# A change to a kernel

A Trainium2 kernel in raw Bass for eight cores. Each change is traced through the code before it is run; then its result is given, and at the end why.

## The inputs

From the reference program:

~~~python
D_MODEL = 1024
BATCH = 1
SEQ = 512
DEPTH = 1
DEC_BATCH = 1
DEC_SEQ = 32
PAST_LEN = 512
CHUNK = 64
EPS = 1e-6
GLA_HEADS = 4
GLA_DK = 128
GLA_DV = 256
GLA_RANK = 16
GLA_TAU = 16.0
SWA_HEADS = 16
SWA_KV_HEADS = 2
SWA_HD = 64
SWA_GROUP = SWA_HEADS // SWA_KV_HEADS
WINDOW = 128
WIN_CHUNKS = WINDOW // CHUNK
D_FF = 2816
GLA_QK_W = GLA_HEADS * GLA_DK
GLA_V_W = GLA_HEADS * GLA_DV
SWA_Q_W = SWA_HEADS * SWA_HD
SWA_KV_W = SWA_KV_HEADS * SWA_HD
SPLITS = (GLA_QK_W, GLA_QK_W, GLA_V_W, GLA_V_W, GLA_RANK,
          SWA_Q_W, SWA_KV_W, SWA_KV_W, D_MODEL, D_MODEL)
IN_W = sum(SPLITS)
kernel_name = "hybrid_gla_swa_macaron_stream_step"
_drawn_inputs = setup_inputs
def setup_inputs(seed: int = 0) -> dict:
    key = jax.random.key(seed)
    ks = jax.random.split(key, 24)
    f32 = jnp.float32
    def nrm(k, shape, scale):
        return jax.random.normal(k, shape, f32) * scale
    L = DEPTH
    return {
        "x_prompt": nrm(ks[0], (BATCH, SEQ, D_MODEL), 1.0),
        "x_sample": nrm(ks[1], (DEC_BATCH, DEC_SEQ, D_MODEL), 1.0),
        "state_gla": nrm(ks[2], (L, DEC_BATCH, GLA_HEADS, GLA_DK, GLA_DV), 1.0),
        "cache_swa_k": nrm(ks[3], (L, DEC_BATCH, WINDOW, SWA_KV_HEADS, SWA_HD), 1.0),
        "cache_swa_v": nrm(ks[4], (L, DEC_BATCH, WINDOW, SWA_KV_HEADS, SWA_HD), 1.0),
        "norm_ffn1": 1.0 + nrm(ks[5], (L, D_MODEL), 0.02),
        "w_ffn1_in": nrm(ks[6], (L, D_MODEL, 2 * D_FF), D_MODEL ** -0.5),
        "w_ffn1_out": nrm(ks[7], (L, D_FF, D_MODEL), D_FF ** -0.5),
        "norm_mix": 1.0 + nrm(ks[8], (L, D_MODEL), 0.02),
        "w_in": nrm(ks[9], (L, D_MODEL, IN_W), D_MODEL ** -0.5),
        "w_gla_gate_up": nrm(ks[10], (L, GLA_RANK, GLA_QK_W), GLA_RANK ** -0.5),
        "b_gla_gate": nrm(ks[11], (L, GLA_QK_W), 0.1),
        "gla_norm": 1.0 + nrm(ks[12], (L, GLA_DV), 0.02),
        "swa_sinks": nrm(ks[13], (L, SWA_HEADS), 0.5),
        "w_branch_gla": nrm(ks[14], (L, GLA_V_W, D_MODEL), GLA_V_W ** -0.5),
        "w_branch_swa": nrm(ks[15], (L, SWA_Q_W, D_MODEL), SWA_Q_W ** -0.5),
        "w_out": nrm(ks[16], (L, D_MODEL, D_MODEL), D_MODEL ** -0.5),
        "norm_ffn2": 1.0 + nrm(ks[17], (L, D_MODEL), 0.02),
        "w_ffn2_in": nrm(ks[18], (L, D_MODEL, 2 * D_FF), D_MODEL ** -0.5),
        "w_ffn2_out": nrm(ks[19], (L, D_FF, D_MODEL), D_FF ** -0.5),
        "norm_final": 1.0 + nrm(ks[20], (D_MODEL,), 0.02),
    }
def setup_inputs(seed=0):
    import zlib
    import numpy as np
    out = dict(_drawn_inputs(seed))
    spreads = {}
    factors = {'norm_ffn1': 4.602,
     'gla_norm': 53.244,
     'swa_sinks': 200.0,
     'norm_ffn2': 20.745,
     'norm_final': 25.809,
     'w_branch_swa': 20.127}
    for name, (base, spread) in spreads.items():
        noise = np.random.default_rng([zlib.crc32(name.encode()), seed]).standard_normal(out[name].shape)
        drawn = base * np.exp(spread * noise) if base else spread * noise
        out[name] = __import__('jax').numpy.asarray(drawn.astype(out[name].dtype))
    for name, factor in factors.items():
        out[name] = (out[name] * factor).astype(out[name].dtype)
    return out
~~~

## The kernel

This version passes the check below. Parts that the changes do not touch are left out, as marked.

~~~python
from contextlib import ExitStack
import concourse.bass as bass
from concourse import mybir
import numpy as np
ALU = mybir.AluOpType
ACT = mybir.ActivationFunctionType
F32 = mybir.dt.float32
F32R = mybir.dt.float32r
AX_X = mybir.AxisListType.X
NCORES = 8
P = 128
D = 1024
KD = D // P
NP, NS = 512, 32
T = NP
OWN = NP // NCORES
PRE = T - OWN
NO = OWN + NS
DFF = 2816
KF = DFF // P
EPS = 1e-6
GH, GDK, GDV, GRANK = 4, 128, 256, 16
GTAU = 16.0
SH, SKV, SHD, WIN = 16, 2, 64, 128
SG = SH // SKV
KEYS_O, KEYS_S = WIN + OWN, WIN + NS
# ... lines 27 to 31 left out
C_GQ, C_GK, C_GV, C_GR, C_GLR = 0, 512, 1024, 2048, 3072
C_SQ, C_SK, C_SV, C_GA, C_GB = 3088, 4112, 4240, 4368, 5392
# ... lines 34 to 36 left out
K_LM = 2 * P
# ... lines 38 to 45 stand in the diff
NSTEP = STEPS_O + STEPS_S
NG = G_SINK + 2 * NSTEP
FO_SPLIT = ((0, 8), (8, 7), (15, 7))
UC = KD * P
BC = 512
KT_UNIT = UC // BC
NB = D // BC
HB = BC // 2
NF2 = DFF // HB
def mixing_order():
    o = []
    def u(*names_and_steps):
        o.extend(("u", n) if isinstance(n, str) else n for n in names_and_steps)
    u("GLR0", ("RS", 0), "SK0", "SV0", ("XI", 0))
    u("GK0", ("XI", 1), ("VK", 0), ("LG", 0), "SQ0.0", ("SP", 0), "SQ0.1", "SQ0.2")
    u("GK1", ("LA", 0), ("LG", 1), "SQ0.3", ("DE", 0), ("SP", 1), "SQ1.0", "SQ1.1", ("QT", 0), ("KD", 0))
# ... lines 62 to 74 stand in the diff
    u("GV5", ("VT", 4), "GB1.3", "GA0.0", ("TH", 1), "GA0.1")
# ... lines 76 to 82 left out
MIX_ORDER = mixing_order()
# ... lines 84 to 90 stand in the diff
def program_order():
    steps, unit, block = [], 0, 0
    def add(kind, name, n_units=0):
# ... lines 94 to 113 left out
    for kind, name in MIX_ORDER:
# ... lines 115 to 136 left out
STEPS, N_UNITS = program_order()
NATIVE_PARTS = {"BS": (1, 3), "BG": (1, 3), "WO": (1, 3), "F2I": (3,)}
NATIVE = {units[0] for kind, name, units, b in STEPS if kind in NATIVE_PARTS and name[1] in NATIVE_PARTS[kind]}
SPLIT_RANK = [sum(v not in NATIVE for v in range(u + 1)) for u in range(N_UNITS)]
PARTED = {kind for kind, name, units, b in STEPS if kind not in ("F1I",) and isinstance(name, tuple)}
PARTS = {kind: 1 + max(name[1] for k, name, _, _ in STEPS if k == kind) for kind in PARTED}
# ... lines 143 to 150 left out
U_MIX = 2 * KF + len(FO_SPLIT) * KD
# ... lines 152 to 158 left out
    bank, before, last, count = [], [], {}, [0, 0]
# ... lines 160 to 165 left out
        last[i] = b
    return bank, before
BANK, BEFORE = bank_order()
RAW, RAW_GROWN = 4, (2, 3, 2)
WPARTS, WPARTS_LATE = 4, 2
AHEAD, AHEAD_LATE, AHEAD_DVE = 3, 5, 3
def slots(grow, none=()):
    found, last, turns, free, size = [], {}, {}, [], 0
# ... lines 174 to 184 left out
        last[s] = u
    return found
U_GROW = UNITS_OF["GB", 1][2], UNITS_OF["GA", 0][2], UNITS_OF["BG", 0][0]
FREED_BY = (("AV", NSTEP - 1), ("LV", GH - 1), ("PS", GH - 1))
U_LATE = UNITS_OF["BS", 0][0]
RAW_SLOT = slots({0: RAW, **dict(zip(U_GROW, RAW_GROWN))})
PART_SLOT = slots({0: WPARTS, U_LATE: WPARTS_LATE}, NATIVE)
def low_on_pool(u):
    full = u < U_MIX or (u < U_F2I and "." not in MIX_UNITS[u - U_MIX])
    return full or (u < U_LATE and u % 2 == 0)
# ... lines 195 to 203 left out
    return found
# ... lines 205 to 213 stand in the diff
        class Region:
            def __init__(self, start, size):
                self.at, self.end = start, start + size
            def place(self, name, shape, dt=F32):
                size = (int(np.prod(shape[1:])) * 4 + 31) // 32 * 32
                assert self.at + size <= self.end, (name, self.at + size - self.end)
                t = nc.alloc_sbuf_tensor_at(name, shape, dt, offset=self.at)
                self.at += size
                return t
        start = (nc.sbuf_base + 63) // 64 * 64
        whole = Region(start, nc.sbuf_usable_end - start)
        raw = [whole.place(f"raw{s}", [P, UC]) for s in range(RAW)]
        wH = [whole.place(f"wH{s}", [P, UC], F32R) for s in range(WPARTS)]
        wL = [whole.place(f"wL{s}", [P, UC], F32R) for s in range(WPARTS)]
        tab = whole.place("tab", [P, NK])
        vec = whole.place("vec", [P, NG])
        rstd = whole.place("rstd", [P, T])
        sqsum = whole.place("sqsum", [P, T])
# ... lines 232 to 248 stand in the diff
        hH = whole.place("hH", [P, KD, T], F32R)
        hL = whole.place("hL", [P, KD, T], F32R)
# ... lines 251 to 258 left out
        GO = r.at
# ... lines 260 to 265 left out
        LATE1 = r.at
# ... lines 267 to 274 stand in the diff
        cvc = r.place("cvc", [P, P])
# ... lines 276 to 279 left out
        probs = r.place("probs", [P, 2, SKV, KEYS_O])
        pts = r.place("pts", [P, 2, SKV, 2, P])
        qg = r.place("qg", [P, GH, NO])
        kg = r.place("kg", [P, GH, NO])
        bo = r.place("bo", [P, GH, NO])
# ... lines 285 to 300 stand in the diff
        LEV = r.at
# ... lines 302 to 309 stand in the diff
        r = Region(H, HSIZE)
# ... lines 311 to 322 left out
        hid2 = Region(HID2, HID + HIDSIZE - HID2).place("hid2", [P, KF, 2, NO], F32R)
# ... lines 324 to 330 stand in the diff
        mx, rden = small[:, 26:28], small[:, 28:30]
        nmax, esum, den, negsink = (small[:, 30 + 2 * NSTEP * i:30 + 2 * NSTEP * (i + 1)] for i in range(4))
# ... lines 333 to 335 left out
        s_const = sem("s_const")
# ... lines 337 to 339 left out
        s_wH = sem("s_wH")
        s_low_pool = sem("s_low_pool")
        s_low_dve = sem("s_low_dve")
        s_unit = sem("s_unit")
        s_att = sem("s_att")
        s_free = sem("s_free")
        s_act = sem("s_act")
        s_dve = sem("s_dve")
        s_gla_row = sem("s_gla_row")
        s_fin_row = sem("s_fin_row")
        s_h = sem("s_h")
# ... lines 351 to 358 left out
        s_tanh = sem("s_tanh")
# ... lines 360 to 365 stand in the diff
# ... lines 366 to 370 left out
        s_A = sem("s_A")
        s_srs = sem("s_srs")
        s_obn = sem("s_obn")
# ... lines 374 to 379 stand in the diff
        s_y = sem("s_y")
        s_out = sem("s_out")
        def parted(u):
            return (s_low_pool if low_on_pool(u) else s_low_dve), LOW_RANK[u]
# ... lines 384 to 386 left out
        def parts(u):
            return wH[PART_SLOT[u][0]], wL[PART_SLOT[u][0]]
        def emptied(kind, name, blocks=1):
            return s_free, BLOCK_OF[kind, name] + blocks
        attention = [(kind, name) for kind, name, units, _ in STEPS if not units and kind not in NO_BLOCK]
        def filled(kind, name):
            if (kind, name) in UNITS_OF:
                return s_unit, UNITS_OF[kind, name][-1] + 1
            return s_att, attention.index((kind, name)) + 1
# ... lines 396 to 402 stand in the diff
            return OWN if f == OWN // 2 else NO
        def attention_shape(s):
            return (KEYS_O, OWN) if s < STEPS_O else (KEYS_S, NS)
        block = ctx.enter_context(nc.Block())
        @block.sync
        def _(sp):
            def load(u):
                s, prev, _ = RAW_SLOT[u]
                n = unit_cols(u)
                if u < 2 * KF:
                    src = w_f1i[u]
                elif u < U_MIX:
                    k, part = divmod(u - 2 * KF, len(FO_SPLIT))
# ... lines 416 to 422 stand in the diff
                    sp.wait_ge(s_unit, prev + 1)
                elif prev is not None:
                    sp.wait_ge(*parted(prev))
                elif s >= RAW:
                    grown = [i for i in range(len(RAW_GROWN)) if s >= RAW + sum(RAW_GROWN[:i])][-1]
# ... lines 428 to 430 left out
            for i in range(KD // 2):
                if i < 2:
                    load(i)
                sp.dma_start(xT[:, 2 * i:2 * i + 2, :], x_in[:, 2 * i:2 * i + 2, :]).then_inc(s_x[i], 16)
            for u in range(2, N_UNITS):
                load(u)
# ... lines 437 to 447 stand in the diff
                    pool.tensor_tensor(low[:, 0:n], raw[RAW_SLOT[u][0]][:, 0:n], high[:, 0:n].bitcast(F32),
                                       ALU.subtract).then_inc(s_low_pool, 1)
        @block.tensor
        def _(pe):
            def mm(out, lhsT, rhs, start=True, stop=True):
                return pe.matmul(out, lhsT, rhs, start=start, stop=stop, skip_group_check=True)
            def bank_free(b):
                if BEFORE[b] is not None:
                    pe.wait_ge(s_free, BEFORE[b] + 1)
                return banks[BANK[b]]
# ... lines 458 to 462 left out
            def full_block(b, units, xH, xL, split=((0, KD),), ready=None):
                out = bank_free(b)
                last = split[-1][0] + split[-1][1]
                for u, (k0, n) in zip(units, split):
                    pe.wait_ge(*parted(u))
                    for k in range(k0, k0 + n):
                        if ready is not None:
                            pe.wait_ge(ready[0], ready[1] + k + 1)
                        m = three(out[:, :], u, k - k0, xH[:, k], xL[:, k], k == 0, k == last - 1)
                    m.then_inc(s_unit, 1)
# ... lines 473 to 504 left out
            def norm(n):
                pe.wait_ge(s_acc, (KD - 1) * (n + 1))
                if n:
                    pe.wait_ge(s_rstd, n)
                mm(norm_bank[:, :], ones, sqsum[:, :]).then_inc(s_nrm, 1)
# ... lines 510 to 526 left out
            for kind, name, units, b in STEPS:
# ... lines 528 to 532 left out
                elif kind == "F1O":
# ... lines 534 to 543 stand in the diff
                    part, last = name[1], name[1] == PARTS[kind] - 1
                    half = min(part * NB // (KD // KT_UNIT), NB - 1)
                    k0 = part * KT_UNIT
                    x, x32, ready = {
# ... lines 548 to 583 left out
                elif kind == "VK":
                    pe.wait_ge(*emptied("SV", 0))
                    out = bank_free(b)
                    for i, (c, n) in enumerate(((0, WIN), (WIN, OWN), (KEYS_O, NS))):
                        m = pe.transpose(out[0:n, i * P:(i + 1) * P], vw[:, c:c + n], ident)
# ... lines 589 to 596 stand in the diff
# ... lines 597 to 599 left out
                    m.then_inc(s_att, 1)
# ... lines 601 to 617 left out
                elif kind == "SC":
# ... lines 619 to 622 left out
                    else:
                        q, k = qs[:, 4 * (name - STEPS_O):4 * (name - STEPS_O) + 4, :], kst_s
                        pe.wait_ge(*emptied("QT", name - STEPS_O))
                    pe.wait_ge(s_kst, 1)
                    mm(bank_free(b)[:, 0:SKV * keys], q.rearrange("p j t -> p (j t)"),
# ... lines 628 to 634 stand in the diff
                            m = pe.transpose(out[0:n, (2 * g + i) * P:(2 * g + i + 1) * P],
                                             probs[:, name % 2, g, i * WIN:i * WIN + n], ident)
                    m.then_inc(s_att, 1)
                elif kind == "AV":
                    keys, rest = attention_shape(name)
                    pe.wait_ge(*emptied("PR", name))
# ... lines 641 to 654 stand in the diff
                    for h in range(GH):
                        m = mm(out[0:NO, h * NO:(h + 1) * NO], kg[:, h], qg[:, h])
                    m.then_inc(s_att, 1)
# ... lines 658 to 669 left out
                elif kind == "OX":
                    pe.wait_ge(s_A, name + 1)
                    pe.wait_ge(*emptied("KT", 0))
                    pe.wait_ge(*emptied("VT", 2 * name + 1, 2))
                    pe.wait_ge(*emptied("PS", name))
# ... lines 675 to 685 stand in the diff
            def link(ins):
                nonlocal links
                links += 1
                ins.then_inc(s_act, 1)
                act.wait_ge(s_act, links)
            def split(u):
                if u in NATIVE:
                    return
                s, prev, _ = PART_SLOT[u]
                n = unit_cols(u)
                act.wait_ge(*arrived(u))
                if prev is not None:
# ... lines 698 to 703 stand in the diff
                    act.wait_ge(s_acc, (KD - 1) * n + k - 2)
                act.activation(sqs[:, k % 2, :] if k else sqsum[:, :], xT[:, k], ACT.Square).then_inc(s_sq, 1)
            def all_rstd(n):
                act.wait_ge(s_nrm, n + 1)
                link(act.activation(rstd[:, :], norm_bank[:, :], ACT.Ln, scale=1.0 / D, bias=eps))
                act.activation(rstd[:, :], rstd[:, :], ACT.Exp, scale=-0.5).then_inc(s_rstd, 1)
# ... lines 710 to 716 stand in the diff
# ... lines 717 to 719 left out
            for kind, name, units, b in STEPS:
# ... lines 721 to 753 left out
# ... lines 754 to 760 stand in the diff
                        act.dma_start(kst_s[rows, g, 0:WIN], cache_kT[rows, :]).then_inc(s_mixin, 16)
                    act.dma_start(gla_row[:, :], rows_gla).then_inc(s_gla_row, 16)
                elif kind == "VK":
                    act.wait_ge(*emptied("SV", 0))
# ... lines 765 to 794 left out
                elif kind == "OQ":
                    act.wait_ge(*emptied("OX", name))
                    link(act.activation(junk[:, 0:GDV], ob[:, name], ACT.Square, accum_out=ssq[0:NO, name:name + 1]))
                elif kind == "GN":
# ... lines 799 to 806 stand in the diff
                    act.wait_ge(*emptied(gate, NB - 1))
                    act.activation(dst[:, :], src[:, :], ACT.Tanh, scale=0.5).then_inc(s_gate, 1)
# ... lines 809 to 811 left out
        def _(dve):
            links = 0
            def link(ins):
                nonlocal links
                links += 1
                ins.then_inc(s_dve, 1)
                dve.wait_ge(s_dve, links)
            def empty(ins, b):
                ins.then_inc(s_free, 1)
                dve.wait_ge(s_free, b + 1)
            def copy(dst, src):
                return dve.tensor_scalar(dst, src, 1.0, None, ALU.mult)
# ... lines 824 to 858 left out
            def gather(dst, src, last=None):
# ... lines 860 to 865 stand in the diff
# ... lines 866 to 868 left out
            dve.wait_ge(s_const, 32)
            for kind, name, units, b in STEPS:
# ... lines 871 to 883 left out
                if kind == "NM":
                    if name == 0:
                        dve.wait_ge(s_rstd, 1)
                    elif name == 1:
# ... lines 888 to 895 left out
                        link(normed(slice(OWN, NO), slice(S0, W0)))
# ... lines 897 to 904 stand in the diff
                        dve.tensor_tensor(xsum, xsq[:, 0:1], xsq[:, 1:2], ALU.add).then_inc(s_xsum, 1)
# ... lines 906 to 959 left out
# ... lines 960 to 972 stand in the diff
                            m = copy(kst_s[rows, g, WIN:KEYS_S], kT[rows, KEYS_O:NWIN])
# ... lines 974 to 1031 left out
                elif kind == "VT":
# ... lines 1033 to 1035 left out
                                    out[:, 0:(NT - 1) * P].rearrange("p (t d) -> p t d", d=P))
# ... lines 1037 to 1043 stand in the diff
                    kept = smax[:, name % 2, 0:SKV * keys].rearrange("p (g k) -> p g k", g=SKV)
                    c = slice(2 * name, 2 * name + 2)
                    if name >= 2:
                        dve.wait_ge(s_pr, name - 1)
# ... lines 1048 to 1052 left out
                    link(dve.tensor_reduce(mx, kept, AX_X, ALU.max))
# ... lines 1054 to 1078 stand in the diff
                    for i, f in enumerate(LEVELS):
# ... lines 1080 to 1089 left out
                elif kind == "GX":
                    dve.wait_ge(s_ge, 1)
                    for i, f in enumerate(LEVELS):
                        n = level_tokens(f)
# ... lines 1094 to 1111 stand in the diff
                    dve.tensor_tensor(alev[0:NO, 0, 0:first], out[0:NO, 0:first], tab[0:NO, K_LM:K_LM + first],
# ... lines 1113 to 1117 left out
                    for i, f in enumerate(LEVELS):
                        n = level_tokens(f)
                        late = A[0:NO, name, 0:n].rearrange("p (a t f) -> p a t f", t=2, f=f)[:, :, 1, :]
                        m = dve.tensor_tensor(late, late,
                                              alev[0:NO, i, 0:n // 2].rearrange("p (a f) -> p a f", f=f), ALU.add)
                        if i + 1 < NLV:
                            link(m)
                    m.then_inc(s_A, 1)
# ... lines 1126 to 1135 stand in the diff
                    link(dve.scalar_tensor_tensor(out=ob[:, :, :], in0=ob[:, :, :], scalar=0.5,
# ... lines 1137 to 1149 left out
def core_table(core):
# ... lines 1151 to 1156 left out
        c[:, K_LM + w * i:K_LM + w * (i + 1)] = (s // (2 * f) == np.arange(w)[None, :] // f) & (s % (2 * f) < f)
# ... lines 1158 to 1165 stand in the diff
def tiles(w):
# ... lines 1167 to 1182 stand in the diff
            q, part = int(name[2]), int(name[4])
            units.append(block_units(own[kind][:, q * BC:(q + 1) * BC])[part])
    return np.stack(units)
def ffn1_units(w_in, w_out):
    first = np.stack([tiles(w_in[:, c0 + j * P:c0 + (j + 1) * P]).reshape(P, UC)
# ... lines 1188 to 1190 left out
    units = []
    first = [block_units(np.concatenate([w_in[:, c0 + j * HB:c0 + (j + 1) * HB] for c0 in (0, DFF)], axis=1))
             for j in range(NF2)]
# ... lines 1194 to 1197 left out
def vector_columns(norm_ffn1, norm_mix, norm_ffn2, b_gate, sinks):
    cols = [v.reshape(-1, P).T for v in (norm_ffn1, norm_mix, norm_ffn2, b_gate)]
    heads = sinks.reshape(SKV, SG)
    for s in range(NSTEP):
# ... lines 1202 to 1208 stand in the diff
    import concourse.bacc as bacc
# ... lines 1210 to 1215 left out
         w_ffn2_out, norm_final))
# ... lines 1217 to 1226 stand in the diff
    shared = {n: np.ascontiguousarray(v) for n, v in shared.items()}
    maps = []
    for core in range(NCORES):
# ... lines 1230 to 1232 left out
        x[PRE - core * OWN:T] = x_prompt[0, 0:(core + 1) * OWN]
# ... lines 1234 to 1240 stand in the diff
    res = run_bass_kernel_spmd(nc, maps, core_ids=list(range(NCORES))).results
    def cache(c):
        return np.ascontiguousarray(c.T).reshape(1, 1, WIN, SKV, SHD)
    last = res[NCORES - 1]
    y = [np.asarray(r["out_0"]) for r in res]
# ... lines 1246 to 1251 stand in the diff
~~~

## The check

Each version is built for the chip and then run in the instruction-level simulator with its race detector on. The run must end, and the outputs must be finite and agree with the reference within bounds. A version can fail by a data race, a semaphore race, a deadlock, NaN or inf, wrong values, a read of memory that it has not written, or a refusal by the build. The simulator fills memory that was never written with NaN and refuses most reads of bytes that still belong to an earlier tile.

## Change 1, to the kernel above

~~~diff
--- before.py
+++ after.py
@@ -38,8 +38,9 @@
 K_WIN = K_LM + NLV * (NO // 2)
 K_RST = K_WIN + KEYS_O
 K_PRE = K_RST + T
-K_OWN, K_SAM, K_EPS, K_1 = K_PRE + 1, K_PRE + 2, K_PRE + 3, K_PRE + 4
-NK = K_PRE + 5
+K_KEEP, K_FIRST, K_EPS, K_1 = K_PRE + 1, K_PRE + 2, K_PRE + 3, K_PRE + 4
+K_ROWS = K_PRE + 5
+NK = K_ROWS + NO
 MASKED = -1e30
 G_FFN1, G_MIX, G_FFN2, G_BG, G_SINK = 0, 8, 16, 24, 28
 STEPS_O, STEPS_S = SG // 2, 2
@@ -62,13 +63,13 @@
     u("GK2", ("LA", 1), ("LG", 2), "SQ1.2", ("DE", 1), ("SP", 2), ("PT", 0), "SQ1.3", "GQ0.0", ("QT", 1), ("KD", 1))
     u("GK3", ("LA", 2), ("LG", 3), "GQ0.1", ("DE", 2), ("SP", 3), ("PT", 1), ("SC", 0), "GQ0.2", ("SC", 1), ("EX", 0),
       "GQ0.3", ("KD", 2))
-    u("GV0", ("PR", 0), ("GT", 0), "GR0.0", ("EX", 1), ("AV", 0), ("LA", 3), ("PT", 2), ("SC", 2), "GR0.1", ("DE", 3),
-      ("PR", 1), ("EX", 2), "GR0.2", ("OT", 0), ("SC", 3), ("KD", 3))
-    u("GV1", ("VT", 0), ("AV", 1), ("PR", 2), "GR0.3", ("EX", 3), ("PT", 3), ("OT", 1), "GR1.0", ("AV", 2), ("GP", 0),
-      ("PR", 3), ("SC", 4), "GR1.1", ("GE", 0), ("OT", 2), ("EX", 4))
-    u("GV2", ("VT", 1), ("AV", 3), ("SC", 5), ("PR", 4), "GR1.2", ("GX", 0), ("OT", 3), ("EX", 5), ("PS", 0), "GR1.3",
-      ("AV", 4), "GB0.0", ("PR", 5))
-    u("GV3", ("VT", 2), ("OT", 4), ("DG", 0), ("KT", 0), "GB0.1", ("AV", 5), ("TH", 0), ("LV", 0), "GB0.2", ("OT", 5), ("LV", 1),
+    u("GV0", ("PN", 0), ("PR", 0), ("GT", 0), "GR0.0", ("EX", 1), ("AV", 0), ("LA", 3), ("PT", 2), ("SC", 2), "GR0.1", ("DE", 3),
+      ("PN", 1), ("PR", 1), ("EX", 2), "GR0.2", ("SC", 3), ("KD", 3))
+    u("GV1", ("VT", 0), ("AV", 1), ("PN", 2), ("PR", 2), "GR0.3", ("EX", 3), ("PT", 3), "GR1.0", ("AV", 2), ("GP", 0),
+      ("PN", 3), ("PR", 3), ("SC", 4), "GR1.1", ("GE", 0), ("EX", 4))
+    u("GV2", ("VT", 1), ("AV", 3), ("SC", 5), ("PN", 4), ("PR", 4), "GR1.2", ("GX", 0), ("EX", 5), ("PS", 0), "GR1.3",
+      ("AV", 4), "GB0.0", ("PN", 5), ("PR", 5))
+    u("GV3", ("VT", 2), ("DG", 0), ("KT", 0), "GB0.1", ("AV", 5), ("TH", 0), ("LV", 0), "GB0.2", ("LV", 1),
       "GB0.3")
     u("GV4", ("VT", 3), ("OX", 0), ("LV", 2), "GB1.0", ("OQ", 0), ("PS", 1), "GB1.1", ("LV", 3), ("OX", 1), "GB1.2",
       ("OQ", 1))
@@ -84,7 +85,7 @@
 MIX_UNITS = [n for kind, n in MIX_ORDER if kind == "u"]
 FULL = ("GLR", "GK", "GV")
 WINDOWED = ("SK", "SV")
-NO_BLOCK = ("RS", "SP", "LA", "DE", "KD", "EX", "GP", "GE", "GX", "OQ", "GN", "TH", "NM", "GO")
+NO_BLOCK = ("PN", "RS", "SP", "LA", "DE", "KD", "EX", "GP", "GE", "GX", "OQ", "GN", "TH", "NM", "GO")
 TWO_BLOCKS = ("VT", "OX")
 F2I_PARTS = ([(j, i) for half in ((0, 1), (2, 3)) for j in range(2) for i in half]
              + [(j, i) for j in range(2, NF2) for i in range(KD // KT_UNIT)])
@@ -205,9 +206,9 @@
 SPLITS_AT = at_step(ahead)
 LOWS_AT = at_step(lambda u: AHEAD_DVE)
 def build(nc, a, outs):
-    (x_in, w_f1i, w_f1o, w_mix, w_f2, table, vectors, gate_up, state_in, cache_kT, cache_vT, cache_v, rows_gla,
+    (x_in, w_f1i, w_f1o, w_mix, w_f2, table, vectors, state_in, cache_kT, cache_vT, cache_v, rows_gla,
          rows_fin) = a
-    o_y, o_state_p, o_state_s, o_kp, o_vp, o_ks, o_vs = outs
+    o_y, o_state, o_kp, o_vp, o_ks, o_vs = outs
     with ExitStack() as ctx:
         def sem(name):
             return ctx.enter_context(nc.semaphore(name))
@@ -232,17 +233,17 @@
         SQS = whole.at
         sqs = whole.place("sqs", [P, 2, T])
         ft = whole.place("ft", [P, T])
+        FS = whole.at
         fs = whole.place("fs", [P, T])
         FP = whole.at
         fp = whole.place("fp", [P, T])
         fg = whole.place("fg", [P, T])
         xt = whole.place("xt", [NO, D])
-        state_o = whole.place("state_o", [P, GH, GDV])
-        state_s = whole.place("state_s", [P, GH, GDV])
+        state = whole.place("state", [P, GH, GDV])
+        gup = whole.place("gup", [3 * 2 * GRANK, GH * GDK], F32R)
         small = whole.place("small", [P, 88])
         A = whole.place("A", [P, GH, NO])
         alev = whole.place("alev", [P, NLV, NO // 2])
-        otok = whole.place("otok", [P, P])
         X, XSIZE = whole.at, KD * T * 4
         xT = whole.place("xT", [P, KD, T])
         H, HSIZE = whole.at, 2 * KD * T * 4
@@ -267,8 +268,7 @@
         kdT = r.place("kdT", [P, GH, NT, P])
         kT = r.place("kT", [P, NWIN])
         vw = r.place("vw", [P, NWIN])
-        GUP = r.at
-        gup = r.place("gup", [GRANK, GH * GDK])
+        kdTo = r.place("kdTo", [P, GH, P])
         kst_o = r.place("kst_o", [P, SKV, KEYS_O])
         kst_s = r.place("kst_s", [P, SKV, KEYS_S])
         vkeys = r.place("vkeys", [P, 3, P])
@@ -285,16 +285,15 @@
         osum = r.place("osum", [P, KD, NO])
         OSHL = r.at
         osHL = r.place("osHL", [P, KD, 2, NO], F32R)
-        kdTs = r.place("kdTs", [P, GH, P])
         gA = r.place("gA", [NO, D])
         gB = r.place("gB", [NO, D])
-        glr, la1, la2 = fs, fp, (ft, fg)
+        la1, la2 = fp, (ft, fg)
         def instead(at, name, shape, dt=F32):
             return nc.alloc_sbuf_tensor_at(name, shape, dt, offset=at)
         ob = instead(OB, "ob", [NO, GH, GDV])
         go = instead(GO, "go", [NO, D])
         tgo = instead(TGO, "tgo", [NO, D])
-        kdTo = instead(GUP, "kdTo", [P, GH, P])
+        glr = instead(FS, "glr", [3 * 2 * GRANK, T], F32R)
         xf = instead(OSHL, "xf", [P, KD, NO])
         raw += [instead(LATE2 + s * UC * 4, f"raw{RAW + s}", [P, UC]) for s in range(RAW_GROWN[0])]
         r = Region(X, XSIZE)
@@ -302,8 +301,7 @@
         lev = r.place("lev", [P, NLV, GH, NO])
         qeb = r.place("qeb", [P, GH, NO])
         kdo = r.place("kdo", [P, GH, NO])
-        qebo = r.place("qebo", [P, GH, NO])
-        qebs = r.place("qebs", [P, GH, NO])
+        qeq = r.place("qeq", [P, GH, NO])
         raw += [instead(X + s * UC * 4, f"raw{RAW + RAW_GROWN[0] + s}", [P, UC]) for s in range(RAW_GROWN[1])]
         mB = Region(X + RAW_GROWN[1] * UC * 4, D * 4).place("mB", [NO, D])
         raw += [instead(LATE1 + s * UC * 4, f"raw{len(raw) + s}", [P, UC]) for s in range(RAW_GROWN[2])]
@@ -324,7 +322,7 @@
         ident, ones = tab[:, K_ID:K_ID + P], tab[:, K_ONE:K_ONE + P]
         eps, one = tab[:, K_EPS:K_EPS + 1], tab[:, K_1:K_1 + 1]
         win_mask = tab[:, K_WIN:K_WIN + KEYS_O]
-        eLo, eLs, ssq, sln, srs = (small[:, 4 * i:4 * i + 4] for i in range(5))
+        eL, ssq, sln, srs = (small[:, 4 * i:4 * i + 4] for i in range(4))
         nb = small[:, 20:24]
         xsq, rs, rs_half, rs_2 = (small[0:NO, c:c + n] for c, n in ((80, 2), (82, 1), (83, 1), (84, 1)))
         xsum = small[0:NO, 85:86]
@@ -360,6 +358,8 @@
         s_hid = sem("s_hid")
         s_hO = sem("s_hO")
         s_mixin = sem("s_mixin")
+        s_gate_low = sem("s_gate_low")
+        s_gate_zero = sem("s_gate_zero")
         s_kst = sem("s_kst")
         s_sp = sem("s_sp")
         s_gb = sem("s_gb")
@@ -374,6 +374,7 @@
         s_gate = sem("s_gate")
         s_nm = sem("s_nm")
         s_pr = sem("s_pr")
+        s_pn = sem("s_pn")
         s_m = sem("s_m")
         s_xt = sem("s_xt")
         s_os = sem("s_os")
@@ -396,7 +397,16 @@
         def unit_cols(u):
             if 2 * KF <= u < U_MIX:
                 return FO_SPLIT[(u - 2 * KF) % len(FO_SPLIT)][1] * P
+            if u == U_MIX:
+                return KD * GRANK + GH * GDK
             return UC
+        def gate_columns(w, u):
+            return w[:, 0:KD * 3 * 2 * GRANK].rearrange("p (k c i r) -> p k c i r", k=KD, c=3, i=2)
+        def gate_raw(u):
+            r = raw[RAW_SLOT[u][0]][:, 0:KD * GRANK].rearrange("p (k r) -> p k r", k=KD)
+            return r.unsqueeze(2).broadcast_to([P, KD, 3, GRANK])
+        def gate_up_raw(u):
+            return raw[RAW_SLOT[u][0]][0:3 * 2 * GRANK, KD * GRANK:KD * GRANK + GH * GDK]
         def halves(x, f, late):
             return x.rearrange("p h (a t f) -> p h a t f", t=2, f=f)[:, :, :, late, :]
         def level_tokens(f):
@@ -416,7 +426,7 @@
                     c0 = FO_SPLIT[part][0] * P
                     src = w_f1o[k][:, c0:c0 + n]
                 elif u < U_F2I:
-                    src = w_mix[u - U_MIX]
+                    src = w_mix[u - U_MIX][:, 0:n]
                 else:
                     src = w_f2[u - U_F2I]
                 if prev in NATIVE:
@@ -437,11 +447,19 @@
             for q in range(NB):
                 sp.wait_ge(s_y, q + 1)
                 sp.dma_start(o_y[:, q * BC:(q + 1) * BC], xt[:, q * BC:(q + 1) * BC]).then_inc(s_out, 16)
-            sp.wait_ge(s_out, 16 * (8 + NB))
+            sp.wait_ge(s_out, 16 * (7 + NB))
         @block.gpsimd
         def _(pool):
             for u in range(N_UNITS):
-                if low_on_pool(u):
+                if u == U_MIX:
+                    gate = gate_columns(parts(u)[0], u)
+                    pool.wait_ge(s_wH, SPLIT_RANK[u])
+                    pool.tensor_tensor(gate[:, :, :, 1], gate_raw(u), gate[:, :, :, 0].bitcast(F32), ALU.subtract
+                                       ).then_inc(s_gate_low, 1)
+                    pool.wait_ge(s_gate_low, 1)
+                    pool.tensor_tensor(gup[:, :], gate_up_raw(u), gup[:, :].bitcast(F32), ALU.subtract
+                                       ).then_inc(s_low_pool, 1)
+                elif low_on_pool(u):
                     n = unit_cols(u)
                     high, low = parts(u)
                     pool.wait_ge(s_wH, SPLIT_RANK[u])
@@ -534,10 +552,19 @@
                     full_block(b, units, hidH, hidL, FO_SPLIT, (s_hid, 0))
                 elif kind == "NM":
                     pass
+                elif kind == "GLR":
+                    out = bank_free(b)
+                    u, rows = units[0], 3 * 2 * GRANK
+                    pe.wait_ge(*parted(u))
+                    pe.wait_ge(s_h, 2 * KD)
+                    for k in range(KD):
+                        gate = parts(u)[0][:, k * rows:(k + 1) * rows]
+                        mm(out[0:rows, :], gate, hH[:, k], start=(k == 0), stop=False)
+                        m = mm(out[0:rows, :], gate, hL[:, k], start=False, stop=(k == KD - 1))
+                    m.then_inc(s_unit, 1)
+                    norm(1)
                 elif kind in FULL:
-                    full_block(b, units, hH, hL, ready=(s_h, KD) if kind == "GLR" else None)
-                    if kind == "GLR":
-                        norm(1)
+                    full_block(b, units, hH, hL)
                 elif kind in WINDOWED:
                     window_block(b, units[0])
                 elif kind in PARTED:
@@ -589,8 +616,7 @@
                     m.then_inc(s_att, 1)
                 elif kind == "LG":
                     pe.wait_ge(*emptied("GLR", 0))
-                    pe.wait_ge(s_mixin, 16 * 4)
-                    mm(bank_free(b)[:, :], gup[:, name * P:(name + 1) * P], glr[0:GRANK, :]).then_inc(s_att, 1)
+                    mm(bank_free(b)[:, :], gup[:, name * P:(name + 1) * P], glr[:, :]).then_inc(s_att, 1)
                 elif kind == "PT":
                     pe.wait_ge(s_kd, name + 1)
                     out = bank_free(b)
@@ -628,7 +654,7 @@
                        k[:, :, :].rearrange("p g k -> p (g k)")).then_inc(s_att, 1)
                 elif kind == "PR":
                     keys, rest = attention_shape(name)
-                    pe.wait_ge(s_pr, name + 1)
+                    pe.wait_ge(s_pn, name + 1)
                     out = bank_free(b)
                     for g in range(SKV):
                         for i, n in enumerate((WIN, rest)):
@@ -641,14 +667,10 @@
                     pe.wait_ge(*emptied("VK", 0))
                     v = (vkeys[:, 0], vkeys[:, 1]) if name < STEPS_O else (cvc, vkeys[:, 2])
                     out = bank_free(b)
-                    for g in range(SKV):
-                        for i, n in enumerate((WIN, rest)):
-                            m = mm(out[:, g * SHD:(g + 1) * SHD], pts[0:n, name % 2, g, i, :],
-                                   v[i][0:n, g * SHD:(g + 1) * SHD], start=(i == 0), stop=(i == 1))
+                    turned = out[:, 0:SKV * P].rearrange("p (g q) -> p g q", g=SKV)
+                    for i, n in enumerate((WIN, rest)):
+                        m = mm(turned, v[i][0:n, :], pts[0:n, name % 2, :, i, :], start=(i == 0), stop=(i == 1))
                     m.then_inc(s_att, 1)
-                elif kind == "OT":
-                    pe.wait_ge(*emptied("AV", name))
-                    pe.transpose(bank_free(b)[:, 0:P], otok[:, :], ident).then_inc(s_att, 1)
                 elif kind == "DG":
                     pe.wait_ge(s_gx, 1)
                     out = bank_free(b)
@@ -675,11 +697,9 @@
                     v = gvo[0:NO, name * GDV:(name + 1) * GDV]
                     out = bank_free(b)
                     mm(out[0:NO, 0:GDV], A[0:NO, name, :], v, stop=False)
-                    mm(out[0:NO, 0:GDV], qebo[:, name], state_o[:, name], start=False, stop=False)
-                    mm(out[0:NO, 0:GDV], qebs[:, name], state_s[:, name], start=False)
+                    mm(out[0:NO, 0:GDV], qeq[:, name], state[:, name], start=False)
                     out = bank_free(b + 1)
-                    mm(out[:, 0:GDV], kdTo[0:NO, name], v)
-                    mm(out[:, GDV:2 * GDV], kdTs[0:NO, name], v).then_inc(s_att, 1)
+                    mm(out[:, 0:GDV], kdTo[0:NO, name], v).then_inc(s_att, 1)
         @block.scalar
         def _(act):
             links = 0
@@ -698,6 +718,12 @@
                     act.wait_ge(s_unit, prev + 1)
                 elif s >= WPARTS:
                     act.wait_ge(s_unit, U_LAST_FULL + 1)
+                if u == U_MIX:
+                    act.activation(gate_columns(wH[s], u)[:, :, :, 0], gate_raw(u), ACT.Copy)
+                    rows = slice(2 * 2 * GRANK, 3 * 2 * GRANK)
+                    act.wait_ge(s_gate_zero, 1)
+                    act.activation(gup[rows, :], gate_up_raw(u)[rows], ACT.Copy).then_inc(s_wH, 1)
+                    return
                 act.activation(wH[s][:, 0:n], raw[RAW_SLOT[u][0]][:, 0:n], ACT.Copy).then_inc(s_wH, 1)
             def square(n, k):
                 if k >= 3:
@@ -710,7 +736,7 @@
             split(0)
             split(1)
             act.dma_start(tab[:, :], table).then_inc(s_const, 16)
-            act.dma_start(state_s[:, :, :], state_in).then_inc(s_const, 16)
+            act.dma_start(state[:, :, :], state_in).then_inc(s_const, 16)
             for k in range(KD):
                 act.wait_ge(s_x[k // 2], 16)
                 square(0, k)
@@ -754,7 +780,6 @@
                 elif kind == "RS":
                     all_rstd(1)
                     act.wait_ge(s_unit, U_MIX)
-                    act.dma_start(gup[:, :], gate_up).then_inc(s_mixin, 16)
                     act.dma_start(cvc[:, :], cache_v).then_inc(s_mixin, 16)
                     for g in range(SKV):
                         rows = slice(g * SHD, (g + 1) * SHD)
@@ -799,8 +824,7 @@
                     link(act.activation(sln[0:NO], ssq[0:NO], ACT.Ln, scale=1.0 / GDV, bias=eps[0:NO]))
                     act.activation(srs[0:NO], sln[0:NO], ACT.Exp, scale=-0.5).then_inc(s_srs, 1)
                     act.wait_ge(*emptied("OX", GH - 1, 2))
-                    act.dma_start(o_state_p, state_o[:, :, :]).then_inc(s_out, 16)
-                    act.dma_start(o_state_s, state_s[:, :, :]).then_inc(s_out, 16)
+                    act.dma_start(o_state, state[:, :, :]).then_inc(s_out, 16)
                     act.dma_start(fin_row[:, :], rows_fin).then_inc(s_fin_row, 16)
                 elif kind == "TH":
                     gate, src, dst = (("GR", go, tgo), ("GB", gB, gB), ("GA", gA, gA))[name]
@@ -860,6 +884,7 @@
                 dve.tensor_copy(dst[:, 0:OWN], src[:, PRE:T])
                 return dve.tensor_copy(dst[:, OWN:NO], src[:, S0:W0])
             dve.wait_ge(s_vec, 16)
+            dve.memset(gup[:, :].bitcast(F32), 0.0).then_inc(s_gate_zero, 1)
             for k in range(KD):
                 dve.wait_ge(s_x[k // 2], 16)
                 split_in(k, G_FFN1)
@@ -897,8 +922,6 @@
                         link(dve.tensor_tensor(osum[:, :, :], osum[:, :, :], vec[:, G_MIX:G_MIX + KD].unsqueeze(2)
                                                .broadcast_to([P, KD, NO]), ALU.mult))
                         all_parts(hO, s_hO)
-                        dve.memset(qebo[:, :, OWN:NO], 0.0)
-                        dve.memset(qebs[:, :, 0:OWN], 0.0)
                         link(dve.memset(lev[:, 0, :, OWN:NO], MASKED))
                     else:
                         dve.wait_ge(s_xsq, NB * (name - 1))
@@ -960,13 +983,17 @@
                 elif kind == "MT":
                     turned_halves(mHL, m32, name, out, b)
                 elif kind == "GLR":
-                    empty(dve.tensor_tensor(glr[0:GRANK, :], out[0:GRANK, :], rstd[0:GRANK, :], ALU.mult), b)
+                    n = 3 * 2 * GRANK
+                    rows = slice(2 * GRANK, 2 * 2 * GRANK)
+                    link(dve.tensor_tensor(la2[1][0:n, :], out[0:n, :], rstd[0:n, :], ALU.mult))
+                    link(copy(glr[:, :], la2[1][0:n, :]))
+                    empty(dve.tensor_tensor(glr[rows, :], la2[1][rows, :], glr[rows, :].bitcast(F32), ALU.subtract), b)
                 elif kind in WINDOWED:
                     dst = kT if kind == "SK" else vw
                     dve.tensor_tensor(dst[:, 0:KEYS_O], out[:, W0:T], rstd[:, W0:T], ALU.mult)
                     empty(dve.tensor_tensor(dst[:, KEYS_O:NWIN], out[:, S0:W0], rstd[:, S0:W0], ALU.mult), b)
                     if kind == "SK":
-                        dve.wait_ge(s_mixin, 16 * 4)
+                        dve.wait_ge(s_mixin, 16 * 3)
                         for g in range(SKV):
                             rows = slice(g * SHD, (g + 1) * SHD)
                             copy(kst_o[rows, g, :], kT[rows, 0:KEYS_O])
@@ -1037,7 +1064,9 @@
                     empty(dve.tensor_copy(gv[0:n, name // 2 % 2, NT - 1, c], out[0:n, (NT - 1) * P:NT * P]), b)
                     empty(dve.tensor_copy(gvo[0:NO, name * P:(name + 1) * P], banks[BANK[b + 1]][0:NO, 0:P]), b + 1)
                 elif kind == "PS":
-                    empty(dve.tensor_copy(state_o[:, name], out[:, 0:GDV]), b)
+                    empty(dve.scalar_tensor_tensor(out=state[:, name], in0=state[:, name],
+                                                   scalar=tab[:, K_FIRST:K_FIRST + 1], in1=out[:, 0:GDV],
+                                                   op0=ALU.mult, op1=ALU.add), b)
                 elif kind == "SC":
                     keys, _ = attention_shape(name)
                     scores = out[:, 0:SKV * keys].rearrange("p (g k) -> p g k", g=SKV)
@@ -1054,25 +1083,30 @@
                     link(dve.scalar_tensor_tensor(out=nmax[:, c], in0=mx, scalar=-SHD ** -0.5, in1=negsink[:, c],
                                                   op0=ALU.mult, op1=ALU.min))
                     dve.tensor_tensor(esum[:, c], sink[:, c], nmax[:, c], ALU.add).then_inc(s_nm, 1)
+                elif kind == "PN":
+                    keys, _ = attention_shape(name)
+                    c = slice(2 * name, 2 * name + 2)
+                    dve.wait_ge(s_pr, name + 1)
+                    link(dve.tensor_tensor(rden, den[:, c], esum[:, c], ALU.add))
+                    link(dve.reciprocal(rden, rden))
+                    kept = probs[:, name % 2, :, 0:keys]
+                    dve.tensor_tensor(kept, kept, rden.unsqueeze(2).broadcast_to([P, SKV, keys]), ALU.mult
+                                      ).then_inc(s_pn, 1)
+                    dve.wait_ge(s_pn, name + 1)
                 elif kind == "PR":
                     _, n = attention_shape(name)
                     turned = out[:, :].rearrange("p (g i q) -> p g i q", g=SKV, i=2)
                     dve.tensor_copy(pts[:, name % 2, :, 0, :], turned[:, :, 0, :])
                     empty(dve.tensor_copy(pts[0:n, name % 2, :, 1, :], turned[0:n, :, 1, :]), b)
                 elif kind == "AV":
-                    c = slice(2 * name, 2 * name + 2)
-                    link(dve.tensor_tensor(rden, den[:, c], esum[:, c], ALU.add))
-                    link(dve.reciprocal(rden, rden))
-                    empty(dve.tensor_tensor(otok[:, :].rearrange("p (g d) -> p g d", g=SKV),
-                                            out[:, 0:P].rearrange("p (g d) -> p g d", g=SKV),
-                                            rden.unsqueeze(2).broadcast_to([P, SKV, SHD]), ALU.mult), b)
-                elif kind == "OT":
                     if name < STEPS_O:
                         dst, t = osum[:, 2 * name:2 * name + 2, 0:OWN], OWN
                     else:
                         s = name - STEPS_O
                         dst, t = osum[:, 4 * s:4 * s + 4, OWN:NO], NS
-                    empty(copy(dst, out[:, 0:P].rearrange("p (j t) -> p j t", t=t)), b)
+                    turned = out[:, 0:SKV * P].rearrange("p (g j t) -> p g j t", g=SKV, t=t)
+                    copy(dst[0:SHD], turned[0:SHD, 0])
+                    empty(copy(dst[SHD:P], turned[SHD:P, 1]), b)
                     if name == NSTEP - 1:
                         all_parts(osHL, s_os)
                 elif kind == "GP":
@@ -1094,18 +1128,17 @@
                         x = lev[:, i, :, 0:n]
                         dve.tensor_tensor(halves(x, f, 0), halves(x, f, 0), halves(kg[:, :, 0:n], f, 0), ALU.mult)
                         dve.tensor_tensor(halves(x, f, 1), halves(x, f, 1), halves(qg[:, :, 0:n], f, 1), ALU.mult)
-                    dve.tensor_copy(eLo.unsqueeze(2), qeb[:, :, OWN - 1:OWN])
-                    dve.tensor_copy(eLs.unsqueeze(2), qeb[:, :, NO - 1:NO])
-                    dve.tensor_tensor(qebo[:, :, 0:OWN], qeb[:, :, 0:OWN], qg[:, :, 0:OWN], ALU.mult)
-                    dve.tensor_tensor(qebs[:, :, OWN:NO], qeb[:, :, OWN:NO], qg[:, :, OWN:NO], ALU.mult)
+                    link(dve.tensor_tensor(qeb[:, :, :], qeb[:, :, :], tab[:, K_ROWS:K_ROWS + NO].unsqueeze(1)
+                                           .broadcast_to([P, GH, NO]), ALU.mult))
+                    dve.tensor_tensor(eL.unsqueeze(2), qeb[:, :, OWN - 1:OWN], qeb[:, :, NO - 1:NO], ALU.add)
+                    dve.tensor_tensor(qeq[:, :, :], qeb[:, :, :], qg[:, :, :], ALU.mult)
                     dve.tensor_tensor(kdo[:, :, :], kdo[:, :, :], kg[:, :, :], ALU.mult).then_inc(s_gx, 1)
                 elif kind == "DG":
                     empty(dve.tensor_tensor(A[0:NO], out[0:NO, 0:GH * NO].rearrange("p (h t) -> p h t", h=GH),
                                             ident[0:NO, 0:NO].unsqueeze(1).broadcast_to([NO, GH, NO]), ALU.mult), b)
                 elif kind == "KT":
                     turned = out[0:NO, :].rearrange("p (h d) -> p h d", h=GH)
-                    dve.tensor_scalar(kdTo[0:NO], turned, tab[0:NO, K_OWN:K_OWN + 1], None, ALU.mult)
-                    empty(dve.tensor_scalar(kdTs[0:NO], turned, tab[0:NO, K_SAM:K_SAM + 1], None, ALU.mult), b)
+                    empty(dve.tensor_scalar(kdTo[0:NO], turned, tab[0:NO, K_KEEP:K_KEEP + 1], None, ALU.mult), b)
                 elif kind == "LV":
                     w = NO // 2
                     first = OWN // 2
@@ -1126,10 +1159,8 @@
                 elif kind == "OX":
                     empty(dve.tensor_copy(ob[:, name], out[0:NO, 0:GDV]), b)
                     grown = banks[BANK[b + 1]]
-                    dve.scalar_tensor_tensor(out=state_o[:, name], in0=state_o[:, name], scalar=eLo[:, name:name + 1],
-                                             in1=grown[:, 0:GDV], op0=ALU.mult, op1=ALU.add)
-                    empty(dve.scalar_tensor_tensor(out=state_s[:, name], in0=state_s[:, name],
-                                                   scalar=eLs[:, name:name + 1], in1=grown[:, GDV:2 * GDV],
+                    empty(dve.scalar_tensor_tensor(out=state[:, name], in0=state[:, name],
+                                                   scalar=eL[:, name:name + 1], in1=grown[:, 0:GDV],
                                                    op0=ALU.mult, op1=ALU.add), b + 1)
                 elif kind == "GN":
                     dve.wait_ge(s_srs, 1)
@@ -1158,8 +1189,10 @@
     c[:, K_WIN:K_WIN + KEYS_O] = np.where(np.arange(KEYS_O) < WIN - core * OWN, MASKED, 0.0)[None, :]
     c[:, K_RST:K_RST + T] = ((np.arange(T) % PRE != 0) & ((core > 0) | (np.arange(T) > S0)))[None, :]
     c[:, K_PRE] = SAMPLE_TILE * P + s[:, 0] >= PRE - core * OWN
-    c[:, K_OWN] = s[:, 0] < OWN
-    c[:, K_SAM] = s[:, 0] >= OWN
+    kept = (np.arange(P) >= OWN) == (core == 0)
+    c[:, K_KEEP] = kept
+    c[:, K_FIRST] = core == 0
+    c[:, K_ROWS:K_ROWS + NO] = kept[None, 0:NO]
     c[:, K_EPS] = EPS
     c[:, K_1] = 1.0
     return c
@@ -1167,16 +1200,21 @@
     return w.reshape(-1, P, w.shape[1]).transpose(1, 0, 2)
 def block_units(w):
     return list(tiles(w).reshape(P, -1, UC).transpose(1, 0, 2))
-def mixing_units(w_in, w_bgla, w_bswa, w_out):
+def mixing_units(w_in, w_bgla, w_bswa, w_out, gate_up):
     heads = w_bswa.reshape(SKV, SG, SHD, D).transpose(1, 0, 2, 3).reshape(SH * SHD, D)
     queries = w_in[:, C_SQ:C_SK].reshape(D, SKV, SG, SHD).transpose(0, 2, 1, 3).reshape(D, SH * SHD)
-    first = {"GK": C_GK, "GV": C_GV, "SK": C_SK, "SV": C_SV, "GL": C_GLR}
+    first = {"GK": C_GK, "GV": C_GV, "SK": C_SK, "SV": C_SV}
+    gate = np.zeros((P, UC), w_in.dtype)
+    gate[:, 0:KD * GRANK] = tiles(w_in[:, C_GLR:C_GLR + GRANK]).reshape(P, KD * GRANK)
+    gate[0:3 * 2 * GRANK, KD * GRANK:KD * GRANK + GH * GDK] = np.tile(gate_up, (3 * 2, 1))
     own = {"GQ": w_in[:, C_GQ:C_GK], "SQ": queries, "GR": w_in[:, C_GR:C_GLR], "GA": w_in[:, C_GA:C_GB],
            "GB": w_in[:, C_GB:], "BS": heads, "BG": w_bgla, "WO": w_out}
     units = []
     for name in MIX_UNITS:
         kind = name[:2]
-        if kind in first:
+        if kind == "GL":
+            units.append(gate)
+        elif kind in first:
             c = first[kind] + int(name[-1]) * P
             units.append(tiles(w_in[:, c:c + P]).reshape(P, UC))
         else:
@@ -1202,7 +1240,7 @@
         j = np.repeat(np.arange(2) + 2 * s, OWN) if s < STEPS_O else np.repeat(np.arange(4) + 4 * (s - STEPS_O), NS)
         cols.append(heads[:, j].T)
     return np.concatenate(cols, axis=1)
-_OUTS = [(NO, D), (P, GH, GDV), (P, GH, GDV), (P, WIN), (P, WIN), (P, WIN), (P, WIN)]
+_OUTS = [(NO, D), (P, GH, GDV), (P, WIN), (P, WIN), (P, WIN), (P, WIN)]
 def kernel(x_prompt, x_sample, state_gla, cache_swa_k, cache_swa_v, norm_ffn1, w_ffn1_in, w_ffn1_out, norm_mix, w_in,
            w_gla_gate_up, b_gla_gate, gla_norm, swa_sinks, w_branch_gla, w_branch_swa, w_out, norm_ffn2, w_ffn2_in,
            w_ffn2_out, norm_final):
@@ -1217,10 +1255,11 @@
     f1i, f1o = ffn1_units(w_ffn1_in[0], w_ffn1_out[0])
     ck, cv = (c[0, 0].reshape(WIN, SKV * SHD) for c in (cache_swa_k, cache_swa_v))
     shared = {
-        "f1i": f1i, "f1o": f1o, "mix": mixing_units(w_in[0], w_branch_gla[0], w_branch_swa[0], w_out[0]),
+        "f1i": f1i, "f1o": f1o, "mix": mixing_units(w_in[0], w_branch_gla[0], w_branch_swa[0],
+                                                                      w_out[0], w_gla_gate_up[0]),
         "f2": ffn2_units(w_ffn2_in[0], w_ffn2_out[0]),
         "vectors": vector_columns(norm_ffn1[0], norm_mix[0], norm_ffn2[0], b_gla_gate[0], swa_sinks[0]),
-        "gate_up": w_gla_gate_up[0], "state": state_gla[0, 0].transpose(1, 0, 2),
+        "state": state_gla[0, 0].transpose(1, 0, 2),
         "ck_t": ck.T, "cv_t": cv.T, "cv": cv,
         "rows_gla": np.repeat(gla_norm, NO, axis=0), "rows_fin": np.repeat(norm_final[None], NO, axis=0),
     }
@@ -1234,7 +1273,7 @@
         maps.append({"x": np.ascontiguousarray(tiles(x.T)), "table": core_table(core), **shared})
     nc = bacc.Bacc("TRN2", target_bir_lowering=False, num_devices=NCORES, dynamic_dma_scratch_size=1024)
     args = [nc.dram_tensor(n, maps[0][n].shape, mybir.dt.from_np(maps[0][n].dtype), kind="ExternalInput").ap()
-            for n in ("x", "f1i", "f1o", "mix", "f2", "table", "vectors", "gate_up", "state", "ck_t", "cv_t", "cv",
+            for n in ("x", "f1i", "f1o", "mix", "f2", "table", "vectors", "state", "ck_t", "cv_t", "cv",
                       "rows_gla", "rows_fin")]
     outs = [nc.dram_tensor(f"out_{i}", shape, F32, kind="ExternalOutput").ap() for i, shape in enumerate(_OUTS)]
     build(nc, args, outs)
@@ -1246,6 +1285,6 @@
     y_prompt = np.concatenate([v[0:OWN] for v in y])[None]
     y_sample = np.ascontiguousarray(y[0][OWN:NO])[None]
     return (y_prompt, y_sample, np.ascontiguousarray(last["out_1"].transpose(1, 0, 2))[None, None],
-            cache(last["out_3"]), cache(last["out_4"]),
-            np.ascontiguousarray(res[0]["out_2"].transpose(1, 0, 2))[None, None],
-            cache(res[0]["out_5"]), cache(res[0]["out_6"]))
+            cache(last["out_2"]), cache(last["out_3"]),
+            np.ascontiguousarray(res[0]["out_1"].transpose(1, 0, 2))[None, None],
+            cache(res[0]["out_4"]), cache(res[0]["out_5"]))
~~~

### Trace

1. Hunks in order.
 - Table: `K_KEEP`, `K_FIRST` and 96 `K_ROWS` columns replace `K_OWN`, `K_SAM`.
 - Order: `PN` steps added (no block), `OT` steps removed.
 - Arguments: `gate_up` input and one state output dropped.
 - SBUF: `state` replaces two tiles; `gup` becomes [96, 512] F32R near the front; `otok` goes; `kdTo` takes the old `gup` place; `kdTs` goes; `glr` is F32R at `FS`; `qeq` replaces `qebo`, `qebs`; `small` is repacked.
 - Semaphores: `s_gate_low`, `s_gate_zero`, `s_pn` added.
 - Unit `U_MIX`: 640 columns, with helpers for the gate views.
 - SP: load width and final count. Pool: two subtracts for `U_MIX`.
 - PE: `GLR`, `LG`, `PR`, `AV`, `OX`.
 - ACT: split of `U_MIX`, one DMA fewer, one state store.
 - DVE: memset, `GLR`, `SK` count, `PS`, `PN`, `AV`, `GX`, `KT`, `OX`.
 - Host: tables, units, outputs.

2. Space. Front region: `state_s` frees 4096 B, `otok` 512 B; `gup` adds 2048 B, the table 384 B. Net is 2176 B less. In region `r`, `kdTo` takes 4·128·4 = 2048 B, the size of the old `gup`, so later offsets hold until `kdTs` drops out. In the X region `qeq` sits at the old `qebo` offset, after `lev`, `qeb`, `kdo`. No growth.

3. `raw` for `U_MIX`. The host fills columns 0:128 with [p, k, r] gate weights and rows 0:96 of 128:640 with `np.tile(gate_up, (6, 1))`; 16·6 = 96 rows. `unit_cols` gives 128 + 512 = 640, and the source is cut to `[:, 0:n]`. The destination line is left out; n is already used there for narrower F1O units.

4. Split of `U_MIX`. ACT writes `gate_columns(...)[:, :, :, 0]`, shape [128, 8, 3, 16], from a raw view broadcast to the same shape. The destination spans 8·96 = 768 of 1024 columns. It then waits `s_gate_zero` ≥ 1 and writes `gup` rows 64:96, incrementing `s_wH` on the second copy only. Is the first copy covered? ACT's queue is strict FIFO, as the Trainium skill's page on PSUM says for ScalarE, and the second copy's completion is the increment Pool waits on.

5. Pool. `low_on_pool(U_MIX)` is true, because "GLR0" has no dot. It waits `s_wH`, writes the i=1 columns as raw − high, waits `s_gate_low`, then sets `gup = raw − gup`. Rows 0:64 were zeroed, so they become the rounded raw; rows 64:96 become the remainder. The memset reaches Pool through ACT's `s_gate_zero` wait and then `s_wH`. `s_low_pool` rises after both reads of raw and after both writes, so the raw slot's reuse through `parted(prev)` is safe. Pool touches SBUF only.

6. PE `GLR`. It waits `parted(u)` and `s_h` ≥ 16. The old form ended at KD + 8 = 16 as well, so no new dependency on later work appears. For k = 0 columns 0:96, k = 4 columns 384:480, k = 7 columns 672:768: these match the (k c i r) layout. Output is 96 × 512 fp32, one bank; start only on the first matmul, which satisfies the clear-then-accumulate rule.

7. DVE `GLR`. `la2[1]` is `fg`, newly used here as scratch. Could an FFN1 user still hold it? The PE block runs after the F1O blocks, which wait on `s_hid`, so the gated values made from the FFN1 scratch exist already. The later `la2` use follows `LG`, which waits for `GLR` to be emptied. The product is linked, `glr` is copied rounded and linked, and rows 32:64 become the remainder; both inputs start at partition 32. The `rstd` wait stands in lines left out and was needed by the old `glr` too.

8. `LG` arithmetic. Row c·32 + i·16 + r pairs glr high, low, high with gup high, high, low. The two i halves sum the high and low gate products. The result is the three-term split product. The dropped `s_mixin` wait guarded the `gup` DMA, which is gone; PE saw `s_low_pool` at `GLR`, after `gup`'s last write.

9. `s_mixin`. Remaining DMAs: `cvc` and two `kst_s` fills, 48 in all; `SK` waits 16·3 = 48. The next DMA, `gla_row`, has its own semaphore.

10. `PN`. DVE waits `s_pr` ≥ name + 1, forms `rden`, and scales `probs[:, name % 2, :, 0:keys]` in place; shapes [128, 2, 192] or [128, 2, 160]. PE `PR` now waits `s_pn`. Are `den` and `esum` ready? The old `AV` drain knew of them through PE's `s_pr` wait; DVE now waits the same value directly. `rden` is protected by links and by the closing `s_pn` wait.

11. Deadlock through `PN`? `EX` 0 stands before `GV0`, `PN` 0 after it; `EX` 1 and `PN` 1 straddle GR0.1; `EX` 2 precedes `PN` 2; `EX` 5 precedes `PN` 5 by way of GB0.0. ACT's `EX` needs `s_nm` from an `SC` drained earlier by DVE. ACT's splits ahead need slots whose earlier units PE has finished (`s_unit`); the lows run three ahead on DVE. No cycle in the printed order.

12. Buffer reuse in attention. `PR` 2 overwrites `pts` slot 0 after DVE drained `AV` 0, which lies earlier in its queue; `PR` 5 comes after `AV` 4, and `AV` 3 drained before that, so slot 1 is free. `probs` slot 0 is refilled by `EX` 2, whose guard against `PR` 0 is in lines left out; `PR` 0 itself now follows `PN` 0, so that guard covers both.

13. `AV`. lhsT is `v[i][0:n, :]` [n, 128], rhs [n, 2, 128], output [(g' d), g, q], 256 columns in one bank. DVE takes rows 0:64 of g = 0 and rows 64:128 of g = 1, with q as (j t): 2·64 or 4·32. The removed `OT` produced the same [(g d), q]. One wait goes with `OT` on PE, `emptied("AV", name)`; it guarded `otok`, which is gone. `all_parts(osHL)` follows `empty`'s wait.

14. State. Core 0 keeps `state·1 + PS`, the others `state·0 + PS`; the input state is finite. Is PS zero on core 0? The printed fill `x[PRE - core * OWN:T]` puts prompt data only from 448 there, and `K_PRE` is 0 for tile rows below PRE = 448, masking the sample tile. So its own queries need no prior state. `kept` is rows ≥ 64 on core 0, rows < 64 elsewhere. After masking, `eL` is the sum of one real and one zero factor. `kdTo` rows are masked alike, so `grown` matches. Core 7's output is the prompt state and core 0's the sample state, as the return takes them.

15. `GX` and `OX`. The masking of `qeb` is linked before `eL` and `qeq` read it. `qeq` is written whole, so losing the NM memsets leaves no gap. PE's `OX` waits `s_A`, later on DVE than `GX`, and `PS`, which wrote `state`. DVE updates `state` only after PE's `s_att` for `OX`.

16. Ends. `small` slices 0:16 do not meet `nb` at 20. `s_out` loses one store, 8 to 7. Outputs 2 to 5 map to kp, vp, ks, vs. Argument order matches on both sides.

17. Weighing. No fault stands in the printed lines. The riskiest new access is `gup`, written by three engines; it closes on `act.wait_ge(s_gate_zero, 1)` followed by Pool's `s_wH` wait and PE's `parted(u)` wait. Residual risk lies in left-out lines and in the builder's view of an F32R tile first zeroed as F32. The forecast is a pass.

Verdict before the run: it passes the check (chance of passing: 86 in 100).

### Result

The version failed with a data race.

~~~text
RaceCondition: Single-core race (core 0)
WRITE(alev_75) without proper synchronization with prior op READ(alev_75) which is DVE instruction #416, but this WRITE is only synchronized with DVE instructions through #415.
Prior Instruction I-6110 : DVE TensorTensor wait:S[s_dve]>=128 out=[dt.float32@A_74_set+1:[[384, 96], [2, 48]]] in=[dt.float32@A_74_set+1:[[384, 96], [2, 48]], dt.float32@alev_75_set+240:[[288, 96], [1, 48]]] op=AluOpType.add  update:S[s_A]++1
Current Instruction I-6113 : DVE TensorTensor out=[dt.float32@alev_75_set+48:[[288, 96], [1, 240]]] in=[dt.float32@bank0_set+48:[[512, 96], [1, 240]], dt.float32@tab_61_set+304:[[1349, 96], [1, 240]]] op=AluOpType.mult  update:S[s_free]++1
~~~

## Trying a fix

I-6110 (DVE #416) is the last add of an `LV` step: it reads `alev` from column 240, level 5, and updates only `s_A`. I-6113 is the next step's bank drain, writing 240 `alev` columns from 48, with DVE synchronized only through #415. `link` covers the earlier adds, not this one, and DVE never waits on `s_A`. Before the change, `OT` 5, with its `empty` wait, stood between `LV` 0 and `LV` 1. The edited line `("LV", 0), "GB0.2", ("LV", 1)` removed it. A repair can make DVE wait for the previous step's `s_A` before `alev` is rewritten. `LV` itself is the place, since that holds for any order; the later `LV` pairs still have `VT` or `PS` drains between them.

~~~diff
--- before.py
+++ after.py
@@ -1143,4 +1143,6 @@
                     w = NO // 2
                     first = OWN // 2
+                    if name:
+                        dve.wait_ge(s_A, name)
                     dve.tensor_tensor(alev[0:NO, 0, 0:first], out[0:NO, 0:first], tab[0:NO, K_LM:K_LM + first],
                                       ALU.mult)
~~~

Each `LV` raises `s_A` once, on its last add, so before step `name` the count `name` means that every earlier read of `alev` has ended. The increment stands earlier in DVE's own queue, so no deadlock arises, and no space or other count changes. The remaining risk is a later fault that this race hid: the state update in `OX`, the merged `kdTo` and `qeq`, or values. Their printed waits and masks hold, so a pass is likely. Chance of passing: 85 in 100.

The patched version passed the check.

The pass confirms that the missing order was DVE's wait for the previous `LV` step; the patched version was not run on a chip. The patch cures the fault and keeps the whole change. Before `LV` 2 and 3 its wait adds nothing, since drains already cover those. It also holds the first drain, whose 32 columns in level 0 the links cover. "DVE never waits on `s_A`" was read past left-out lines.

## Why change 1 failed

The rule that decides the case is the detector's: reuse of a buffer between two DVE compute instructions needs an observed completion of the last reader on that engine, and the order of its queue is not enough. In the passing kernel the wait for a later DVE instruction, inside `empty`, gave that by accident.

For a chip this is not settled. The Trainium skill's VectorE page measures a stale read after a write, and there one intervening DVE op removed it; that is not this case of a write after a read.

The trace in hindsight. Step 13 stopped short: "One wait goes with `OT` on PE, `emptied("AV", name)`". `OT` also called `bank_free(b)` on PE, which can wait, and carried a DVE wait, inside `empty(copy(dst, ...), b)`. The step looked at what `OT` guarded for its own buffers and not at what its drain ordered for the neighbours in the queue. No step visited `alev`.

The printed code was enough to suspect it: the hunk of the mixing order takes the `OT` entry from between two `LV` steps, and the `LV` loop is shown with its last add unlinked. It was not enough to prove it: the racing write, from column 48 of `alev`, stands in left-out lines, and only the message prints it.

Step 17's "No fault stands in the printed lines" falls with this. The buffer and count checks of steps 2, 6, 9 and 12 hold on recount. The patched version passed, so the check found no second fault behind this one.

To carry over. When a change removes or moves a drain step, list the waits inside its helpers on the draining engine too, and check whether its neighbours in the order reuse a scratch buffer whose last use on that engine was ordered only by that wait.
